# A change to a kernel

A Trainium2 kernel in Tile. Each change is traced through the code before it is run; then its result is given, and at the end why.

## The inputs

From the reference program:

~~~python
D_MODEL = 1024
BATCH = 1
SEQ = 512
DEPTH = 1
D_FF = 2816
RMS_EPS = 1e-6
N_DIR = 2
D_HYENA = 512
HYENA_ORDER = 2
HYENA_BANDS = 16
HYENA_EMB = 2 * HYENA_BANDS + 1
HYENA_FFN = 64
HYENA_MIN_DECAY = abs(math.log(1e-2)) / 1.5
HYENA_MAX_DECAY = abs(math.log(1e-2)) / 0.3
FILTER_EPS = 1e-6
D_RWKV = 512
RWKV_HEAD = 64
RWKV_HEADS = D_RWKV // RWKV_HEAD
DECAY_LORA = 64
AAA_LORA = 64
GATE_LORA = 160
GN_EPS = 64e-5
N_HY_IN = 3 * D_HYENA
N_RW_IN = 3 * D_RWKV + N_DIR * (DECAY_LORA + AAA_LORA) + GATE_LORA
N_GATE = 2 * D_MODEL
N_IN = N_HY_IN + N_RW_IN + N_GATE
DEPTH_2 = 2
N_A = DEPTH_2 // 2
N_B = DEPTH_2 - N_A
A_HEADS = 8
A_QK_DIM = D_MODEL // 2 // A_HEADS
A_V_DIM = D_MODEL // A_HEADS
A_QK_W = A_HEADS * A_QK_DIM
A_V_W = A_HEADS * A_V_DIM
A_IN_WIDTH = 2 * A_QK_W + A_V_W + 2 * A_HEADS + A_V_W
A_CHUNK = 128
B_HEADS = 8
B_Q_LORA = 384
B_KV_LORA = 256
B_NOPE = 128
B_ROPE = 64
B_V = 128
B_QBLOCK = 128
ROPE_THETA = 10000.0
D_FF_2 = 4 * D_MODEL
EPS = 1e-6
def setup_inputs(seed=0):
    out = dict(first_inputs(seed))
    for name, value in second_inputs(seed + 1).items():
        if name != "x":
            out[name + "_2"] = value
    return out
def setup_inputs(seed=0):
    import zlib
    import numpy as np
    out = dict(_drawn_inputs(seed))
    spreads = {}
    factors = {'rw_w2': 3.657,
     'rw_k_k': 5.124,
     'rw_k_a': 3.487,
     'rw_ln_w': 4.85,
     'rw_ln_b': 8.0,
     'ffn2_norm': 3.066,
     'norm_g_2': 3.071,
     'a_head_g_2': 8.0,
     'kv_ada_b_2': 3.66,
     'kv_norm_g_2': 8.0,
     'kv_latent_g_2': 8.0,
     'b_q_latent_g_2': 8.0}
    for name, (base, spread) in spreads.items():
        noise = np.random.default_rng([zlib.crc32(name.encode()), seed]).standard_normal(out[name].shape)
        drawn = base * np.exp(spread * noise) if base else spread * noise
        out[name] = __import__('jax').numpy.asarray(drawn.astype(out[name].dtype))
    for name, factor in factors.items():
        out[name] = (out[name] * factor).astype(out[name].dtype)
    return out
~~~

## The kernel

This version passes the check below. Parts that the changes do not touch are left out, as marked.

~~~python
import itertools
import math
from contextlib import ExitStack
import numpy as np
import concourse.bacc as bacc
import concourse.bass as bass
import concourse.tile as tile
from concourse import mybir
from concourse.bass_utils import run_bass_kernel_spmd
F32 = mybir.dt.float32
F32R = mybir.dt.float32r
I32 = mybir.dt.int32
AF = mybir.ActivationFunctionType
ALU = mybir.AluOpType
AX = mybir.AxisListType
PSUM = bass.MemoryType.PSUM
DRAM = bass.MemoryType.DRAM
EXP_HALF = math.exp(-0.5)
TWO_PI = 2.0 * math.pi
EVEN_ODD = np.concatenate([np.arange(0, 512, 2), np.arange(1, 512, 2)])
HALVES = (slice(0, 256), slice(256, 512))
_VECS = [
# ... lines 23 to 27 left out
_COL = {}
# ... lines 29 to 32 left out
N_COLS = _n
_CST = [
# ... lines 35 to 37 left out
_CS = {}
# ... lines 39 to 42 left out
N_CST = _n
N_EARLY = _CS["inv"]
def _columns(v):
    v = np.asarray(v).reshape(-1)
    pad = -len(v) % 128
    if pad:
        v = np.concatenate([v, np.zeros(pad, v.dtype)])
    return v.reshape(-1, 128).T
def _pad_cols(w, n):
    return np.concatenate([w, np.zeros(w.shape[:-1] + (n - w.shape[-1],), w.dtype)], axis=-1)
def _blocks(w):
    k, m = w.shape
    return np.ascontiguousarray(w.reshape(k // 128, 128, m // 128, 128).transpose(2, 1, 0, 3))
def _flat(w):
    b = _blocks(w)
    return np.ascontiguousarray(b.transpose(1, 0, 2, 3).reshape(128, -1, 128))
def _wide(w):
    k, m = w.shape
    return np.ascontiguousarray(w.reshape(k // 256, 2, 128, m // 512, 512).transpose(3, 0, 2, 1, 4))
def _constants():
    c = np.zeros((128, N_CST), np.float64)
    def put(name, v):
        v = np.asarray(v)
        c[: v.shape[0], _CS[name]: _CS[name] + v.shape[1]] = v
    i = np.arange(128)
    put("ident", np.eye(128))
    put("blk", (i[:, None] // 64 == i[None] // 64))
    same = i[:, None] // 64 == i[None] // 64
    put("tri", np.concatenate([
        same & (i[:, None] <= i[None]), same & (i[:, None] >= i[None])], 1))
    s, t = i[:, None] % 64, np.arange(64)[None]
    sign = np.where(i[:, None] < 64, -1.0, 1.0)
    put("mab", np.concatenate([sign * (s < t), sign * (s > t)], 1))
    put("mrb", np.concatenate([s <= t, s >= t], 1))
    put("i64", s == t)
    put("negt", -(EVEN_ODD / 511.0).reshape(4, 128).T)
    put("inv", np.tile((10000.0 ** (-np.arange(32) / 32.0))[:, None], (4, 1)))
    put("sgn", np.where(i // 32 % 2 == 0, -1.0, 1.0)[:, None])
    put("cmask", i[:, None] <= i[None])
    put("cneg", np.where(i[None] <= i[:, None], 0.0, -1e30))
    f, n = np.arange(256)[None], EVEN_ODD[:, None]
    half = TWO_PI * (f + 0.5) * (n + 0.5) / 1024.0
    whole = TWO_PI * (f + 0.5) * n / 1024.0
    d = [z.reshape(4, 128, 256) for z in (np.cos(half), np.sin(half), np.cos(whole), np.sin(whole))]
    d += [z.T.reshape(2, 128, 512) for z in (np.cos(half), np.sin(half))]
    d = np.stack([z.transpose(1, 0, 2).reshape(128, 1024) for z in d])
    pos = EVEN_ODD.astype(np.float32)
# ... lines 90 to 94 left out
def _arrays(p):
# ... lines 96 to 104 left out
    a["w_in"] = _blocks(np.concatenate([_pad_cols(w_in[:, 1536:3488], 2048), w_in[:, :1536], w_in[:, 3488:]], 1))
    for n in ("hy_out", "rw_out", "w_out"):
        a[n] = _blocks(f[n])
    a["hw1"] = np.concatenate([f["hy_ffn_w1"], f["hy_ffn_b1"][None]])
# ... lines 109 to 134 left out
    a["b_out"] = _blocks(f["b_w_out_2"][0])
    a["mlp1"] = np.stack([_blocks(w) for w in f["mlp_w1_2"]])
    a["mlp2"] = np.stack([_blocks(w) for w in f["mlp_w2_2"]])
    a["ada"] = np.concatenate([
# ... lines 139 to 151 left out
class _Pool:
    def __init__(s, K, name, side):
        s.K = K
        s.cm = K.tc.tile_pool(name=name, bufs=1, side=side, reuse_waits="tile")
        s.pool = s.cm.__enter__()
    def t(s, tag, bufs=1, dt=F32, shape=(128, 512)):
        s.K.n += 1
        return s.pool.tile(list(shape), dt, name=f"{tag}{s.K.n}", tag=tag, bufs=bufs)
    def pair(s, tag, bufs=1):
        t = s.t(tag, bufs, F32R, (128, 2, 512))
        return t[:, 0, :], t[:, 1, :]
    def load(s, tag, bufs, src, rows=128):
        t = s.t(tag, bufs)
        s.K.nc.sync.dma_start(t[0:rows, :], src)
        return t
    def close(s):
        s.cm.__exit__(None, None, None)
def _run(steps):
    for _ in steps:
        pass
def _step(side, n):
    for _ in range(n):
        next(side, None)
class _Kernel:
    NRAW, NW, NHOLD, NMM, NSM = 3, 3, 5, 4, 4
    def __init__(s, tc, nc, a, ctx):
        s.tc, s.nc, s.a, s.n = tc, nc, a, 0
        s.cp = ctx.enter_context(tc.tile_pool(name="const", bufs=1))
        s.pp = ctx.enter_context(tc.tile_pool(name="ps", bufs=1, space=PSUM))
        s.dp = ctx.enter_context(tc.tile_pool(name="dr", bufs=1, space=DRAM))
# ... lines 182 to 190 left out
    def mm(s):
        s.n += 1
        return s.pp.tile([128, 512], F32, name=f"mm{s.n}", tag="mm", bufs=s.NMM)
    def sm(s):
        s.n += 1
        return s.pp.tile([128, 512], F32, name=f"sm{s.n}", tag="sm", bufs=s.NSM)
    def const(s, shape, dt=F32):
        s.n += 1
        return s.cp.tile(list(shape), dt, name=f"c{s.n}")
    def dram(s, shape, dt=F32):
        s.n += 1
        return s.dp.tile(list(shape), dt, name=f"d{s.n}")
    def pool(s, name, side="left"):
        return _Pool(s, name, side)
    def col(s, name, k=0):
        o = _COL[name] + k
        return s.cols[:, o:o + 1]
    def cs(s, name, lo=0, hi=None):
        w, o, c = dict(_CST)[name], _CS[name], s.cst
        if o >= N_EARLY:
            o, c = o - N_EARLY, s.cst2
        return c[:, o + lo:o + (w if hi is None else hi)]
    def late(s, X):
        s.cst2 = X.t("cst2", shape=(128, N_CST - N_EARLY))
        s.nc.scalar.dma_start(s.cst2[:, :], s.a["cst"][:, N_EARLY:])
    def wload(s, ap, hold=False):
        nc = s.nc
        k = ap.shape[1]
        raw = s.wp.t("wr", s.NRAW, F32, (128, 8, 128))
        hi, lo = [(s.hp if hold else s.wp).t(n, s.NHOLD if hold else s.NW, F32R, (128, 8, 128)) for n in ("wh", "wl")]
        nc.sync.dma_start(raw[:, 0:k, :], ap)
        nc.scalar.copy(hi[:, 0:k, :], raw[:, 0:k, :])
        nc.vector.tensor_tensor(lo[:, 0:k, :], raw[:, 0:k, :], hi[:, 0:k, :].bitcast(F32), ALU.subtract)
        return hi, lo
    def split(s, src, pair, scale=None):
        nc = s.nc
        hi, lo = pair
        if scale is None:
            nc.scalar.copy(hi, src)
            nc.vector.tensor_tensor(lo, src, hi.bitcast(F32), ALU.subtract)
        else:
            nc.scalar.activation(hi, src, AF.Copy, scale=scale)
            nc.vector.scalar_tensor_tensor(lo, src, scale, hi.bitcast(F32), ALU.mult, ALU.subtract)
        return pair
    def mac(s, ps, w, x, start, stop):
        nc = s.nc
        (whi, wlo), (xhi, xlo) = w, x
        nc.tensor.matmul(ps, whi, xhi, start=start, stop=False)
        nc.tensor.matmul(ps, whi, xlo, start=False, stop=False)
        nc.tensor.matmul(ps, wlo, xhi, start=False, stop=stop)
    def linear(s, ps, ap, xs):
        n = ap.shape[1]
        parts = -(-n // 8)
        step = -(-n // parts)
        ws = [s.wload(ap[:, i:min(i + step, n)]) for i in range(0, n, step)]
        for k in range(n):
            hi, lo = ws[k // step]
            s.mac(ps, (hi[:, k % step, :], lo[:, k % step, :]), xs[k], k == 0, k == n - 1)
    def columns(s, blocks, xs, put):
        for m, ap in enumerate(blocks):
            ps = s.mm()
            s.linear(ps[:, :], ap, xs)
            put(m, slice(0, 512), ps[:, :])
    def weights(s):
        s.n += 1
        s.gp = s.pool(f"xg{s.n}", "right")
        s.xg, s.rg = [s.gp.pair("xg", 8) for _ in range(8)], s.gp.t("rg")
        s.wp = s.pool(f"w{s.n}", "right")
    def unweights(s):
        s.wp.close()
        s.gp.close()
    def hold(s, side="right"):
        s.n += 1
        s.hp = s.pool(f"hold{s.n}", side)
    def unhold(s):
        s.hp.close()
    def project(s, blocks, xs, put, then):
        ws = []
        for ts in HALVES:
            for m, ap in enumerate(blocks):
                if len(ws) == m:
                    ws.append(s.wload(ap, m < s.NHOLD))
                ps, (hi, lo) = s.mm(), ws[m]
                for k in range(len(xs)):
                    s.mac(ps[:, ts], (hi[:, k, :], lo[:, k, :]), [z[:, ts] for z in xs[k]], k == 0, k == len(xs) - 1)
                put(m, ts, ps[:, ts])
            then(ts)
    def lead(s, blocks, xs, hold=True, between=None):
        ws = [s.wload(ap, hold) for ap in blocks]
        ps = [s.mm() if hold and i < s.NMM else s.sm() for i in range(len(blocks))]
        for ts in HALVES:
            for k in range(len(xs)):
                for (hi, lo), p in zip(ws, ps):
                    s.mac(p[:, ts], (hi[:, k, :], lo[:, k, :]), [z[:, ts] for z in xs[k]], k == 0, k == len(xs) - 1)
            if between and ts == HALVES[0]:
                between()
        return ps
    def flat(s, ap):
        n, w = ap.shape[1], None
        for i in range(n):
            if i % 8 == 0:
                w = s.wload(ap[:, i:min(i + 8, n)])
            yield w[0][:, i % 8, :], w[1][:, i % 8, :]
    def wide(s, ap, xs):
        nc = s.nc
        kc = ap.shape[1]
        for n in range(ap.shape[0]):
            ps = [s.mm() for _ in range(4)]
            for i in range(kc):
                whi, wlo = [w.rearrange("p a b -> p (a b)").rearrange("p (k m) -> p k m", k=2) for w in s.wload(
                    ap[n, i].rearrange("p k (a b) -> p (k a) b", a=4))]
                for j in range(2):
                    k = 2 * i + j
                    for t in range(4):
                        ts = slice(128 * t, 128 * t + 128)
                        s.mac(ps[t][:, :], (xs[k][0][:, ts], xs[k][1][:, ts]), (whi[:, j, :], wlo[:, j, :]),
                              k == 0, k == 2 * kc - 1)
            for t in range(4):
                yield n, t, ps[t]
    def rstd(s, P, acc, n, eps=0, ones=None, tag="rs"):
        nc = s.nc
        ps = s.sm()
        nc.tensor.matmul(ps[:, :], s.ones[:, :] if ones is None else ones, acc[:, :], start=True, stop=True)
        r = P.t(tag)
        nc.scalar.activation(r[:, :], ps[:, :], AF.Sqrt, scale=1.0 / n, bias=s.eps[:, eps:eps + 1])
        nc.vector.reciprocal(r[:, :], r[:, :])
        return r
    def sumsq(s, P, acc, src, tag="sq"):
        nc = s.nc
        sq = P.t(tag, 2)
        nc.scalar.activation(sq[:, :], src, AF.Square)
        if acc is not None:
            nc.gpsimd.tensor_tensor(sq[:, :], acc[:, :], sq[:, :], ALU.add)
        return sq
    def squares(s, P, xs, ts, n, out):
        nc, acc = s.nc, [None, None]
        for k, x in enumerate(xs):
            q, eng = k % 2, (nc.vector, nc.gpsimd)[k % 2]
            sq = P.t("sa" if acc[q] is None else "sq", 4, shape=(128, 256))
# ... lines 330 to 335 left out
        ps = s.sm()
        acc = [t for t in acc if t is not None]
        for i, t in enumerate(acc):
            nc.tensor.matmul(ps[:, 0:256], s.ones[:, :], t[:, :], start=i == 0, stop=i == len(acc) - 1)
        nc.scalar.activation(out, ps[:, 0:256], AF.Sqrt, scale=1.0 / n, bias=s.eps[:, 0:1])
        nc.vector.reciprocal(out, out)
    def prep(s, P, x, gname):
        def half(ts):
            for k in range(8):
                s.split(x[k][:, ts], [z[:, ts] for z in s.xg[k]], s.col(gname, k))
            _run(s.squares(P, x, ts, 1024, s.rg[:, ts]))
        return half
    def normed(s, P, x, gname):
        nc, rs = s.nc, s.rg
        def half(ts):
            _run(s.squares(P, x, ts, 1024, rs[:, ts]))
            for k in range(8):
                t = P.t("g2", 3, shape=(128, 256))
                nc.vector.scalar_tensor_tensor(t[:, :], x[k][:, ts], s.col(gname, k), rs[:, ts], ALU.mult, ALU.mult)
                s.split(t[:, :], [z[:, ts] for z in s.xg[k]])
        return half
    def shifted(s, P, x, rs, mods, ts):
        nc = s.nc
        for k in range(8):
            t = P.t("g2", 3, shape=(128, 256))
            sc, sh = mods[0][:, k:k + 1], mods[1][:, k:k + 1]
            hi, lo = [z[:, ts] for z in s.xg[k]]
            nc.vector.scalar_tensor_tensor(t[:, :], x[k][:, ts], sc, rs[:, ts], ALU.mult, ALU.mult)
            nc.scalar.activation(hi, t[:, :], AF.Identity, bias=sh)
            nc.vector.scalar_tensor_tensor(lo, t[:, :], sh, hi.bitcast(F32), ALU.add, ALU.subtract)
    def modulated(s, P, x, mods):
        rs = P.t("rs", 2)
        def half(ts):
            _run(s.squares(P, x, ts, 1024, rs[:, ts]))
            s.shifted(P, x, rs, mods, ts)
        return rs, half
    def residual(s, P, x, y, gcol, ts):
        nc = s.nc
        rs = P.t("rs", 2)
        _run(s.squares(P, y, ts, 1024, rs[:, ts]))
        for k in range(8):
            t = P.t("g2", 3, shape=(128, 256))
            nc.vector.scalar_tensor_tensor(t[:, :], y[k][:, ts], gcol[:, k:k + 1], rs[:, ts], ALU.mult, ALU.mult)
            (nc.vector, nc.gpsimd)[k % 3 == 0].tensor_tensor(x[k][:, ts], x[k][:, ts], t[:, :], ALU.add)
    def mlp(s, X, x, l, gcol, follow, beside=None):
        nc, a = s.nc, s.a
        hs = s.xg
        first = s.lead([a["mlp1"][l, f] for f in range(5)], hs)
        s.unhold()
        P = s.pool(f"mlp{l}")
        y = [P.t("y", 8) for _ in range(8)]
        side = iter(beside() if beside else ())
        for q in range(4):
            h = []
            for f in range(8 * q, 8 * q + 8):
                if f < len(first):
                    ps = first[f]
                else:
                    ps = s.sm() if f == len(first) else s.mm()
                    s.linear(ps[:, :], a["mlp1"][l, f], hs)
                t = P.t("r", 3)
                nc.scalar.activation(t[:, :], ps[:, :], AF.Relu)
                nc.gpsimd.tensor_tensor(t[:, :], t[:, :], t[:, :], ALU.mult)
                h.append(s.split(t[:, :], P.pair("h", 8)))
                _step(side, 2 if f > 7 else 0)
            def put(m, ts, ps):
                if q == 0:
                    nc.scalar.copy(y[m][:, ts], ps)
                else:
                    nc.vector.tensor_tensor(y[m][:, ts], y[m][:, ts], ps, ALU.add)
                _step(side, 2)
            w = [a["mlp2"][l, m, :, 8 * q:8 * q + 8] for m in range(8)]
            if q < 3:
                s.columns(w, h, put)
            else:
                for _ in side:
                    pass
                s.hold()
                out, after = follow()
                def then(ts):
                    s.residual(X, x, y, gcol, ts)
                    after(ts)
                s.project(w, h, put, then)
        P.close()
        return out
    def ffn(s, X, x, wgu, wdn, follow, beside=None, rate=2, first=None, groups=(8, 7, 7)):
        nc, xg, rs = s.nc, s.xg, s.rg
        f0, first = 0, first or s.lead([wgu[f, j] for f in range(2) for j in range(2)], xg)
        s.unhold()
        P = s.pool("ffn")
        side = iter(beside() if beside else ())
        for n in groups:
            h = []
            for f in range(f0, f0 + n):
                if 2 * f < len(first):
                    pg, pu = first[2 * f:2 * f + 2]
                else:
                    pg, pu = [s.sm() if 2 * f == len(first) else s.mm() for _ in range(2)]
                    s.linear(pg[:, :], wgu[f, 0], xg)
                    s.linear(pu[:, :], wgu[f, 1], xg)
                t1, t2 = P.t("g", 2), P.t("up", 2)
                nc.vector.tensor_tensor(t1[:, :], pg[:, :], rs[:, :], ALU.mult)
                nc.scalar.activation(t1[:, :], t1[:, :], AF.Silu)
                nc.vector.tensor_tensor(t2[:, :], pu[:, :], rs[:, :], ALU.mult)
                nc.gpsimd.tensor_tensor(t1[:, :], t1[:, :], t2[:, :], ALU.mult)
                h.append(s.split(t1[:, :], P.pair("h", max(groups))))
                _step(side, rate if f > 5 else 0)
            def put(m, ts, ps):
                nc.vector.scalar_tensor_tensor(x[m][:, ts], ps, 0.5, x[m][:, ts], ALU.mult, ALU.add)
                _step(side, rate)
            w = [wdn[m, :, f0:f0 + n] for m in range(8)]
            f0 += n
            if f0 < 22:
                s.columns(w, h, put)
            else:
                for _ in side:
                    pass
                s.hold()
                out, after = follow()
                s.project(w, h, put, after)
        P.close()
        return out
def _reduce(K, ang, n):
    nc = K.nc
    big = 12582912.0
    nc.vector.tensor_scalar(n, ang, 1.0 / TWO_PI, big, ALU.mult, ALU.add)
    nc.vector.tensor_scalar(n, n, big, None, ALU.subtract)
    c1 = 6.28125
    c2 = float((np.array([TWO_PI - c1], np.float32).view(np.uint32) & np.uint32(0xFFFFF000)).view(np.float32)[0])
    c3 = float(np.float32(TWO_PI - c1 - c2))
    for c in (c1, c2, c3):
        nc.vector.scalar_tensor_tensor(ang, n, -c, ang, ALU.mult, ALU.add)
def _sin(K, ang):
    lim = 3.1415925
    K.nc.vector.tensor_scalar(ang, ang, lim, -lim, ALU.min, ALU.max)
    K.nc.scalar.activation(ang, ang, AF.Sin)
def _dft(K, P, j, shape, width=1536):
    raw = P.t("kt", shape=(128, width))[:, 0:1024]
    K.nc.sync.dma_start(raw, K.a["dft"][j])
    pair = [P.t(f"dft{j}", 2, F32R, (128, 1024)) for _ in range(2)]
    K.split(raw, [t[:, :] for t in pair])
    return [t.rearrange("p (k n) -> p k n", k=shape) for t in pair]
def _filters(K, kd):
    nc, a = K.nc, K.a
    P = K.pool("filters", "right")
# ... lines 481 to 485 left out
    ps = K.sm()
# ... lines 487 to 492 left out
    ps = K.sm()
# ... lines 494 to 500 left out
    for o in range(2):
        for hf in range(2):
# ... lines 503 to 510 left out
            for m in range(4):
# ... lines 512 to 524 left out
                for op in (ALU.add, ALU.subtract):
                    t = P.t("pqr", 2, shape=(128, 256))
                    nc.gpsimd.tensor_tensor(t[:, :], e[:, 0, :], e[:, 1, :], op)
                    pr = P.t("pq", 8, F32R, (128, 2, 256))
                    pq.append(K.split(t[:, :], (pr[:, 0, :], pr[:, 1, :])))
                yield
            yield
# ... lines 532 to 541 left out
            for f in range(2):
                eo = []
                for e in range(2):
                    ps = K.sm()
                    for ri, mat in enumerate((c0, s0)):
                        for m in range(2):
                            K.mac(ps[:, 256 * ri:256 * ri + 256], [z[:, 2 * e + m, 128 * f:128 * f + 128] for z in mat],
                                  pq[2 * (2 * e + m) + ri], m == 0, m == 1)
                    eo.append(ps)
                od, kt = P.t("od"), P.t("kt", shape=(128, 1536)).rearrange("p (j r c) -> p j r c", j=2, r=3)
                nc.scalar.copy(od[:, :], eo[1][:, :])
                for j, op in enumerate((ALU.add, ALU.subtract)):
                    nc.vector.tensor_tensor(kt[:, j, 0:2, :], eo[0].rearrange("p (r c) -> p r c", r=2),
                                            od.rearrange("p (r c) -> p r c", r=2), op)
# ... lines 556 to 561 left out
def _win_rest(K, P, ud, gd):
    nc, a = K.nc, K.a
    for m in range(12):
        ps = K.mm()
        K.linear(ps[:, :], a["w_in"][16 + m], K.xg)
        u = P.t("u", 2)
        nc.scalar.activation(u[:, :], ps[:, :], AF.Identity, scale=K.col("hcw", 12 + m), bias=K.col("hcb", m))
# ... lines 569 to 571 left out
    for m in range(16):
        ps = K.mm()
        K.linear(ps[:, :], a["w_in"][28 + m], K.xg)
        u = P.t("u", 2)
        nc.scalar.activation(u[:, :], ps[:, :], AF.Sigmoid)
        nc.sync.dma_start(gd[m], u[:, :])
def _hyena(K, P, D, mats, ud, kd, yd):
# ... lines 579 to 581 left out
    def zpair():
        Q, bufs = next(ring)
        t = Q.t("zt", bufs, F32R, (128, 2, 256))
        return t[:, 0, :], t[:, 1, :]
    def tok(src):
        for tt in range(4):
            ps = K.mm()
            o = 256 * (tt % 2) + tt // 2
            for p in range(2):
                nc.tensor.transpose(ps[:, 128 * p:128 * p + 128], src[p][:, o:o + 255:2], K.cs("ident"))
            yield tt, ps[:, 0:256]
    def spectrum(o, hf, zt):
        out = []
        for f in range(2):
# ... lines 596 to 599 left out
            for e in range(2):
                ps = K.mm()
                for ri, mat in enumerate((cm, sn)):
                    for k in range(2):
                        K.mac(ps[:, 256 * ri:256 * ri + 256], [z[:, 2 * e + k, 128 * f:128 * f + 128] for z in mat],
                              zt[2 * e + k], k == 0, k == 1)
                eo.append(ps)
# ... lines 607 to 626 left out
    def values(hf):
        u = D.t("kt", shape=(128, 1024)).rearrange("p (h t) -> p h t", h=2)
        for p in range(2):
            nc.sync.dma_start(u[:, p, :], ud[8 + 2 * hf + p])
        return [u[:, p, :] for p in range(2)]
# ... lines 632 to 665 left out
    for _ in range(4):
        for z in steps:
            next(z, None)
def _c8(x):
    return x.rearrange("p (c t) -> p c t", c=8)
def _rwkv_in(K, P1, F, first, order, rd, sd):
    nc, a = K.nc, K.a
    c0 = F.t("c0", shape=(128, 16))
# ... lines 674 to 709 left out
    def __init__(s, d):
        s.d = d
        s.order = list(range(8)) if d == 0 else list(range(7, -1, -1))
        s.b1, b2 = (0, 1) if d == 0 else (1, 0)
        s.r1, s.r2 = slice(32 * s.b1, 32 * s.b1 + 32), slice(32 * b2, 32 * b2 + 32)
def _rwkv_front(K, P, F, D, td, ad, rd, kd):
# ... lines 716 to 724 left out
    for p in range(4):
        r, k, kk = [F.load(n, 1, rd[j + p])[:, :] for n, j in (("lr", 0), ("lk", 4), ("lkk", 16))]
        ps = K.sm()
# ... lines 728 to 751 left out
        A, B = P.t("ar", 4, shape=(128, 8, 2, 64)), P.t("bk", 4, shape=(128, 8, 2, 64))
# ... lines 753 to 767 left out
        for c2 in range(2):
            for hh in range(2):
# ... lines 770 to 777 left out
                for g, n, o in ((ga, "mab", 0), (gr, "mrb", 64)):
                    nc.vector.tensor_tensor(g[:, us, :], pv[:, :, o:o + 64], K.cs(n, 64 * d, 64 * d + 64)
                                            .unsqueeze(1).to_broadcast([128, 4, 64]), ALU.mult)
        D.ga.append(ga)
        D.gr.append(gr)
        for b in range(2):
            nc.sync.dma_start(dm[b, 16 * p:16 * p + 16].rearrange("u s t -> s u t"),
# ... lines 785 to 801 left out
def _rwkv_back(K, P, D, rd, y0):
    nc, a, d, r1, r2 = K.nc, K.a, D.d, D.r1, D.r2
    vts, bts = [], []
    for p in range(4):
# ... lines 806 to 817 left out
        ps = K.sm()
# ... lines 819 to 821 left out
        ps = K.sm()
# ... lines 823 to 828 left out
            def u8(x):
                return x.rearrange("p (u t) -> p u t", u=8)
# ... lines 831 to 862 left out
        for c in range(8):
            for hh in range(2):
                hs = slice(64 * hh, 64 * hh + 64)
                u = 2 * c + hh
                nc.tensor.matmul(pz[hs, 64 * c:64 * c + 64], ga[0:64, u, :], gr[0:64, u, :], start=True, stop=True)
                nc.tensor.matmul(pm[hs, 64 * c:64 * c + 64], ga[0:64, u, :], bt[0:64, u, :], start=True, stop=True)
        nc.vector.tensor_tensor(A[:, :, 1, :], _c8(pz[:, :]), A[:, :, 1, :], ALU.add)
        nc.vector.tensor_tensor(A[:, :, 0, :], _c8(pm[:, :]), K.cs("i64").unsqueeze(1).to_broadcast([128, 8, 64]), ALU.add)
        vts.append(vt)
        bts.append(bt)
    st = [[None] for _ in range(4)]
    for n, c in enumerate(D.order[:-1]):
        for p in range(4):
            ps = K.sm()
            for hh in range(2):
                hs = slice(64 * hh, 64 * hh + 64)
                u = 2 * c + hh
                nc.tensor.matmul(ps[hs, 0:64], bts[p][:, u, :], vts[p][:, u, :], start=True, stop=n == 0)
                if n:
                    nc.tensor.matmul(ps[hs, 0:64], D.ar[p][hs, c, 0, :], st[p][n][hs, :], start=False, stop=True)
            z = P.t(f"st{p}", 7, shape=(128, 64))
            nc.vector.tensor_scalar(z[:, :], ps[:, 0:64], D.pc[:, 8 * p + c:8 * p + c + 1], None, ALU.mult)
            st[p].append(z)
    for p in range(4):
        ps = K.sm()
        for n, c in enumerate(D.order):
            for hh in range(2):
                hs = slice(64 * hh, 64 * hh + 64)
                u = 2 * c + hh
                nc.tensor.matmul(ps[hs, 64 * c:64 * c + 64], vts[p][:, u, :], D.gr[p][:, u, :], start=True, stop=n == 0)
                if n:
                    nc.tensor.matmul(ps[hs, 64 * c:64 * c + 64], st[p][n][hs, :], D.ar[p][hs, c, 1, :],
                                     start=False, stop=True)
        y = P.t("t1")
        if d == 0:
# ... lines 898 to 903 left out
def _rwkv_tail(K, T, p, y, rd, sd, kd):
# ... lines 905 to 912 left out
    ps = K.sm()
# ... lines 914 to 917 left out
    ps = K.sm()
    nc.tensor.matmul(ps[:, :], br[:, :], kr[:, :], start=True, stop=True)
    nc.vector.tensor_tensor(v[:, :], ps[:, :], v[:, :], ALU.mult)
    ps, r = K.sm(), T.t("rv", 2, shape=(128, 8))
# ... lines 922 to 925 left out
    gate = K.sm()
    nc.tensor.matmul(gate[:, :], g0[:, 128 * p:128 * p + 128], s0[:, :], start=True, stop=False)
    nc.tensor.matmul(gate[:, :], g1[0:32, 128 * p:128 * p + 128], s1[0:32, :], start=False, stop=True)
    ps = K.sm()
    for j in range(4):
# ... lines 931 to 936 left out
    nc.vector.tensor_tensor(z[:, :], z[:, :], gate[:, :], ALU.mult)
    K.split(z[:, :], K.xg[4 + p])
def _mixer(K, xd, kd):
    nc, a = K.nc, K.a
    gd, ud, yh, y0, rd, sd, kr = [K.dram([n, 128, 512]) for n in (16, 12, 4, 4, 20, 2, 4)]
    order = (12, 13, 4, 0, 8, 5, 1, 9, 6, 2, 10, 7, 3, 11, 14, 15)
    first = K.lead([a["w_in"][m] for m in order[:5]], K.xg)
    K.unhold()
    P1, R, F = K.pool("win", "right"), K.pool("rwkv"), K.pool("front")
    low = _rwkv_in(K, P1, F, first, order, rd, sd)
    fwd, bwd = _Dir(0), _Dir(1)
    _rwkv_front(K, R, F, fwd, *low, rd, kr)
    for _ in _rwkv_back(K, R, fwd, rd, y0):
# ... lines 950 to 952 left out
    D = K.pool("dft")
    mats = [_dft(K, D, j, 4, 1024) for j in range(2)]
    _win_rest(K, P1, ud, gd)
    P1.close()
    K.unweights()
    C = K.pool("conv", "right")
    _hyena(K, C, D, mats, ud, kd, yh)
    C.close()
    D.close()
    T = K.pool("tail")
    K.weights()
    M1 = K.pool("merge1", "right")
    for p in range(4):
        K.split(M1.load("g", 8, yh[p])[:, :], K.xg[p])
    def gated(P, j, m, name, bufs):
        g = P.load("g", bufs, gd[8 * j + m])
        ps = K.mm()
        K.linear(ps[:, :], a[name][m], K.xg[4 * j:4 * j + 4])
        nc.vector.tensor_tensor(g[:, :], g[:, :], ps[:, :], ALU.mult)
        return g
    for p, y in _rwkv_back(K, R, bwd, rd, y0):
        _rwkv_tail(K, T, p, y, rd, sd, kr)
    hy = [gated(M1, 0, m, "hy_out", 8) for m in range(8)]
    T.close()
    R.close()
    X = K.pool("x")
    K.hold("left")
    M = K.pool("merge2")
    x = [X.load("x", 8, xd[k]) for k in range(8)]
    merged = []
    for m in range(8):
        g = gated(M, 1, m, "rw_out", 3)
        nc.vector.tensor_tensor(g[:, :], g[:, :], hy[m][:, :], ALU.add)
        merged.append(K.split(g[:, :], K.xg[m] if m < 4 else M.pair("merged", 4)))
    M1.close()
    def put(m, ts, ps):
        nc.vector.tensor_tensor(x[m][:, ts], x[m][:, ts], ps, ALU.add)
    half = K.prep(X, x, "g2")
    K.project([a["w_out"][m] for m in range(8)], merged, put, half)
    M.close()
    return x, X
def _rotary(K, Y, P):
    nc = K.nc
    K.sin, K.cos = Y.t("sin"), Y.t("cos")
    sin, cos, pi = K.sin[:, :], K.cos[:, :], P.t("acc", 4, dt=I32)
    nc.sync.dma_start(pi[:, :], K.a["pos"].to_broadcast([128, 512]))
    nc.vector.tensor_copy(sin, pi[:, :])
    nc.vector.tensor_scalar(sin, sin, K.cs("inv"), None, ALU.mult)
    _reduce(K, sin, P.t("acc", 4)[:, :])
    nc.vector.tensor_scalar(cos, sin, 0.5, None, ALU.mult)
    _sin(K, sin)
    _sin(K, cos)
    nc.scalar.activation(cos, cos, AF.Square)
    nc.vector.tensor_scalar(cos, cos, -2.0, 1.0, ALU.mult, ALU.add)
    nc.vector.tensor_scalar(sin, sin, K.cs("sgn"), None, ALU.mult)
def _ada(K, X, mods, layer, Y=None):
    nc, a = K.nc, K.a
    P = K.pool(f"ada{layer}", "right")
    o = _COL["c"]
    cond = P.t("cond", shape=(128, 8))
    nc.scalar.activation(cond[:, :], K.cols[:, o:o + 8], AF.Silu)
    base, groups = (0, 3) if layer == 0 else (12, 4)
    rd = K.dram([4 * groups, 512])
    for g4 in range(groups):
        accs = []
        for j in range(4):
            acc = P.t("acc", 4)
            for k in range(8):
                if k % 2 == 0:
                    w = P.t("ada", 3, shape=(128, 2, 512))
                    nc.sync.dma_start(w[:, :, :], a["ada"][base + 4 * g4 + j, :, k:k + 2])
                c = cond[:, k:k + 1]
                if k == 0:
                    nc.vector.tensor_scalar(acc[:, :], w[:, 0, :], c, None, ALU.mult)
                else:
                    nc.vector.scalar_tensor_tensor(acc[:, :], w[:, k % 2, :], c, acc[:, :], ALU.mult, ALU.add)
                if k % 2:
                    yield
            accs.append(acc)
        ps = K.sm()
        for j in range(4):
# ... lines 1034 to 1046 left out
    def part(i):
        return raw[:, 8 * i:8 * i + 8]
    def times(x, g, plus):
        t = X.t("modc", 9, shape=(128, 8))
        nc.vector.scalar_tensor_tensor(t[:, :], x, plus, K.cols[:, g:g + 8], ALU.add, ALU.mult)
        return t
    n = _COL["ng"] + 32 * layer
    mods.append((times(part(1), n, 1.0), part(0), times(part(2), n + 8, 0.0),
                 times(part(4), n + 16, 1.0), part(3), times(part(5), n + 24, 0.0)))
    if layer == 1:
        mods.append((times(part(7), _COL["kvg"], 1.0), part(6)))
def _mlstm(K, X, x, gcol, follow):
    nc, a = K.nc, K.a
    hs = K.xg
    first = K.lead([a["aw_g"][0]] + [a["aw_qk"][m] for m in range(4)], hs)
    K.unhold()
    P = K.pool("mlstm")
    ps = first[0]
    ig, lf, e, mn = P.t("mx", 2), P.t("wt", 2), P.t("mx", 2), P.t("wt", 2)
    fs = slice(32, 40)
# ... lines 1067 to 1070 left out
    nc.scalar.activation(e[fs, :], e[fs, :], AF.Ln, bias=1.0)
    nc.vector.tensor_scalar(mn[fs, :], lf[fs, :], 0.0, None, ALU.min)
    nc.vector.tensor_tensor(mn[fs, :], mn[fs, :], e[fs, :], ALU.subtract)
    lft = P.t("lft", shape=(128, 4, 8))
# ... lines 1075 to 1107 left out
    for m in range(8):
        if m < 4:
            ps = first[1 + m]
        else:
            ps = K.mm()
            K.linear(ps[:, :], a["aw_qk"][m], hs)
        t = P.t("qk", 8)
        nc.scalar.activation(t[:, :], ps[:, :], AF.Copy, scale=1.0 if m < 4 else 0.125)
        qk.append(t)
    vt = [P.t("v", 4, shape=(128, 8, 129)) for _ in range(4)]
    for t in range(4):
        nc.gpsimd.memset(vt[t][:, :, 128:129], 1.0)
    for n, t, ps in K.wide(a["aw_v"], hs):
        nc.scalar.copy(vt[t][:, 4 * n:4 * n + 4, 0:128], ps.rearrange("p (h e) -> p h e", h=4))
    og = []
    for m in range(8):
        ps = K.mm()
        K.linear(ps[:, :], a["aw_o"][m], hs)
        t = P.t("og", 8)
        nc.scalar.activation(t[:, :], ps[:, :], AF.Sigmoid)
        og.append(t)
    hn = [P.t("hn", 4, shape=(128, 8, 128)) for _ in range(4)]
    def finish(h0, n, small):
        den, ssq, sc = [small[:, i, 0:n, :] for i in range(3)]
        nc.vector.tensor_tensor(den, den, ent[:, h0:h0 + n, :], ALU.max)
        nc.vector.reciprocal(den, den)
        nc.vector.tensor_tensor(sc, den, den, ALU.mult)
        nc.vector.tensor_tensor(sc, sc, ssq, ALU.mult)
        nc.scalar.activation(sc, sc, AF.Sqrt, scale=1.0 / 128, bias=K.eps[:, 0:1])
        nc.vector.reciprocal(sc, sc)
        nc.vector.tensor_tensor(sc, sc, den, ALU.mult)
        for i in range(n):
            h, ps = h0 + i, K.sm()
            for t in range(4):
                nc.vector.tensor_scalar(hn[t][:, h, :], hn[t][:, h, :], sc[:, i, t:t + 1], None, ALU.mult)
                nc.tensor.transpose(ps[:, 128 * t:128 * t + 128], hn[t][:, h, :], K.cs("ident"))
            t2 = P.t("t2", 2)
            nc.vector.scalar_tensor_tensor(t2[:, :], ps[:, :], K.col("hg", h), og[h][:, :], ALU.mult, ALU.mult)
            K.split(t2[:, :], K.xg[h])
    def scores(h):
        hp = slice(64 * (h % 2), 64 * (h % 2) + 64)
        q, k = qk[h // 2], qk[4 + h // 2]
        pb = K.sm()
        nc.tensor.matmul(pb[:, :], sel[:, h, :], mp[:, :], start=True, stop=True)
        ss = []
        for j in range(4):
            o = 128 * j
            ps = K.mm()
            nc.tensor.matmul(ps[:, o:512], k[hp, o:o + 128], q[hp, o:512], start=True, stop=True)
            wt, st = P.t("wt", 2), P.t(f"ss{j}", 2, shape=(128, 512 - o))
            nc.scalar.activation(wt[:, o:512], pb[:, o:512], AF.Exp, scale=-1.0, bias=gt[:, j, h:h + 1])
            nc.vector.scalar_tensor_tensor(st[:, :], wt[:, o:512], 1.0, ps[:, o:512], ALU.min, ALU.mult)
            nc.gpsimd.tensor_tensor(st[:, 0:128], st[:, 0:128], K.cs("cmask"), ALU.mult)
            ss.append(st)
        return ss
    groups, ss, small = {0: 3, 3: 3, 6: 2}, scores(0), None
    for h in range(8):
        nxt = scores(h + 1) if h < 7 else None
        done = None
        if h in groups:
            done = (h0, groups[h0], small) if h else None
            h0, small = h, P.t("small", 2, shape=(128, 3, 4, 4))
        for t in range(4):
            ps = K.sm()
            for j in range(t + 1):
                nc.tensor.matmul(ps[:, 0:129], ss[j][:, 128 * (t - j):128 * (t - j) + 128], vt[j][:, h, :],
                                 start=j == 0, stop=j == t)
            nc.scalar.copy(hn[t][:, h, :], ps[:, 0:128])
            nc.scalar.activation(small[:, 0, h - h0, t:t + 1], ps[:, 128:129], AF.Abs)
            sq = P.t("sqh", 2, shape=(128, 128))
            nc.scalar.activation(sq[:, :], hn[t][:, h, :], AF.Square, accum_out=small[:, 1, h - h0, t:t + 1])
        ss = nxt
        if done:
            finish(*done)
    finish(h0, groups[h0], small)
    P.close()
    return _out(K, X, x, a["aw_out"], gcol, follow)
def _out(K, X, x, w, gcol, follow):
    P = K.pool("out")
    y = [P.t("y", 8) for _ in range(8)]
    K.hold()
    def put(m, ts, ps):
        K.nc.scalar.copy(y[m][:, ts], ps)
    out, after = follow()
    def then(ts):
        K.residual(X, x, y, gcol, ts)
        after(ts)
    K.project([w[m] for m in range(8)], K.xg, put, then)
    P.close()
    return out
def _mla(K, X, x, rs, mods, gcol, follow):
    nc, a = K.nc, K.a
    kva = K.lead([a["kv_a"][m] for m in (2, 3, 0, 1)], K.xg)
    for ts in HALVES:
        K.shifted(X, x, rs, mods, ts)
    K.unhold()
    P = K.pool("mla")
    def rotate(pa, pb, out):
        t = P.t("pe", 3)
        nc.vector.tensor_tensor(out, pa, K.cos[:, :], ALU.mult)
        nc.vector.tensor_tensor(t[:, :], pb, K.sin[:, :], ALU.mult)
        nc.gpsimd.tensor_tensor(out, out, t[:, :], ALU.add)
    def latent(products, gname, out):
        n, cs, rs = len(products), [], P.t("rl")
        for ps in products:
            t = P.t("lat", 3)
            nc.scalar.copy(t[:, :], ps[:, :])
            cs.append(t)
        stats = [K.squares(X, cs, ts, 128 * n, rs[:, ts]) for ts in HALVES]
        for z in stats:
            next(z)
        yield
        for z in stats:
            _run(z)
        for m in range(n):
            nc.vector.scalar_tensor_tensor(cs[m][:, :], cs[m][:, :], K.col(gname, m), rs[:, :], ALU.mult, ALU.mult)
            t = P.t("pt", 2, F32R, (128, 1280)) if n == 2 else P.t("latp", 3, F32R, (128, 1024))
            out.append(K.split(cs[m][:, :], (t[:, 0:512], t[:, 512:1024])))
    kr = P.t("kr")
    rotate(kva[0][:, :], kva[1][:, :], kr[:, :])
    ckv, cq = [], []
    steps = latent(kva[2:], "klg", ckv)
    next(steps)
    qa = K.lead([a["q_a"][m] for m in range(3)], K.xg, False, lambda: _run(steps))
    steps = latent(qa, "qlg", cq)
    next(steps)
    kn, w = [], K.flat(a["kv_n"])
    for h in range(8):
        ps = K.mm()
        for k in range(2):
            K.mac(ps[:, :], next(w), ckv[k], k == 0, k == 1)
        t = P.t("kn", 8)
        nc.scalar.copy(t[:, :], ps[:, :])
        kn.append(t)
        if h == 7:
            _run(steps)
    vt = [P.t("v", 4, shape=(128, 1024)) for _ in range(4)]
    for n, t, ps in K.wide(a["kv_v"], ckv):
        nc.scalar.copy(vt[t][:, 512 * n:512 * n + 512], ps[:, :])
    qn, w = [], K.flat(a["q_b"])
    for h in range(8):
        ps = K.mm()
        for k in range(3):
            K.mac(ps[:, :], next(w), cq[k], k == 0, k == 2)
        t = P.t("qn", 8)
        nc.scalar.copy(t[:, :], ps[:, :])
        qn.append(t)
    qa, qr = [], []
    for m in range(8):
        ps = K.mm()
        for k in range(3):
            K.mac(ps[:, :], next(w), cq[k], k == 0, k == 2)
        if m < 4:
            t = P.t("qr", 4)
            nc.scalar.copy(t[:, :], ps[:, :])
            qr.append(t)
        else:
            t = qr[m - 4]
            rotate(t[:, :], ps[:, :], t[:, :])
    scale = 192.0 ** -0.5
    def probabilities(h):
# ... lines 1269 to 1271 left out
        for t in range(4):
            n, ts = 128 * t + 128, slice(128 * t, 128 * t + 128)
            ps = K.mm()
            nc.tensor.matmul(ps[:, 0:n], qn[h][:, ts], kn[h][:, 0:n], start=True, stop=False)
            nc.tensor.matmul(ps[:, 0:n], qr[h // 2][hp, ts], kr[hp, 0:n], start=False, stop=True)
            nc.vector.tensor_tensor(ps[:, ts], ps[:, ts], K.cs("cneg"), ALU.add)
            mx, sm = P.t("mxs", 4, shape=(128, 1)), P.t("sum", 4, shape=(128, 1))
# ... lines 1279 to 1283 left out
            nc.vector.tensor_scalar(pe[:, :], pe[:, :], sm[:, :], None, ALU.mult)
            out.append(pe)
        return out
    nxt = probabilities(0)
    for h in range(8):
# ... lines 1289 to 1297 left out
        ps = K.sm()
# ... lines 1299 to 1301 left out
        nc.scalar.copy(t2[:, :], ps[:, :])
        K.split(t2[:, :], K.xg[h])
    P.close()
    return _out(K, X, x, a["b_out"], gcol, follow)
def _program(tc, nc, a, out):
    with ExitStack() as ctx:
        K = _Kernel(tc, nc, a, ctx)
        mods = []
        K.weights()
        F = K.pool("x1")
        x = [F.t("x", 8) for _ in range(8)]
        K.hold()
        gu = a["ffn1_gu"]
        for ts in HALVES:
            for k in range(8):
                nc.sync.dma_start(x[k][:, ts], a["x"][k, :, ts])
            for k in range(8):
                K.split(x[k][:, ts], [z[:, ts] for z in K.xg[k]], K.col("g1", k))
            if ts == HALVES[0]:
                ws = [K.wload(gu[f, j], True) for f in range(2) for j in range(2)]
        stats = [K.squares(F, x, ts, 1024, K.rg[:, ts]) for ts in HALVES]
        for z in stats:
            next(z)
        first = [K.mm() for _ in ws]
        for ts, z in zip(HALVES, stats):
            for (hi, lo), p in zip(ws, first):
                for k in range(8):
                    K.mac(p[:, ts], (hi[:, k, :], lo[:, k, :]), [z[:, ts] for z in K.xg[k]], k == 0, k == 7)
            _run(z)
        def mixer():
            xd, half = K.dram([8, 128, 512]), K.normed(F, x, "gm")
            def after(ts):
                half(ts)
                for k in range(8):
                    nc.sync.dma_start(xd[k, :, ts], x[k][:, ts])
            return xd, after
        kd = K.dram([2, 2, 2, 128, 1536])
        xd = K.ffn(F, x, a["ffn1_gu"], a["ffn1_dn"], mixer, lambda: _filters(K, kd), 1, first)
        F.close()
        x, X = _mixer(K, xd, kd)
        K.late(X)
        def layer0():
            rs, half = K.modulated(X, x, mods[0])
            rf = X.t("rs", 2)
            def after(ts):
                _run(K.squares(X, x, ts, 1024, rf[:, ts]))
                for k in range(8):
                    nc.vector.scalar_tensor_tensor(x[k][:, ts], x[k][:, ts], K.col("gf", k), rf[:, ts], ALU.mult, ALU.mult)
                half(ts)
            return rs, after
        def layer1():
            return K.modulated(X, x, mods[2])
        def end():
            def after(ts):
                for k in range(8):
                    nc.sync.dma_start(out[k, :, ts], x[k][:, ts])
            return None, after
        K.ffn(X, x, a["ffn2_gu"], a["ffn2_dn"], layer0, lambda: _ada(K, X, mods, 0))
        _mlstm(K, X, x, mods[0][2], lambda: K.modulated(X, x, mods[0][3:5]))
        Y = K.pool("rotary")
# ... lines 1362 to 1364 left out
        K.mlp(X, x, 1, mods[1][5], end)
        K.unhold()
        X.close()
        K.unweights()
def kernel(**inputs):
    a = _arrays(inputs)
    nc = bacc.Bacc("TRN2", target_bir_lowering=False, num_devices=1)
    aps = {k: nc.dram_tensor(k, v.shape, mybir.dt.from_np(v.dtype), kind="ExternalInput").ap() for k, v in a.items()}
    out = nc.dram_tensor("out", (8, 128, 512), F32, kind="ExternalOutput").ap()
    with tile.TileContext(nc) as tc:
        _program(tc, nc, aps, out)
    r = run_bass_kernel_spmd(nc, [a], core_ids=[0])
    y = np.asarray(r.results[0]["out"]).reshape(1024, 512)
    return np.ascontiguousarray(y.T)[None]
~~~

## The check

Each version is built for the chip and then run in the instruction-level simulator with its race detector on. The run must end, and the outputs must be finite and agree with the reference within bounds. A version can fail by a data race, a semaphore race, a deadlock, NaN or inf, wrong values, a read of memory that it has not written, or a refusal by the build. The simulator fills memory that was never written with NaN and refuses most reads of bytes that still belong to an earlier tile. Tile gives a tile its slot at its first write; tiles of one tag take their slots in the order in which the code first writes them, while other ready work may be reordered; a deadlock over slots is found when the kernel is built.

## Change 1, to the kernel above

~~~diff
--- before.py
+++ after.py
@@ -238,11 +238,11 @@
         nc.tensor.matmul(ps, whi, xhi, start=start, stop=False)
         nc.tensor.matmul(ps, whi, xlo, start=False, stop=False)
         nc.tensor.matmul(ps, wlo, xhi, start=False, stop=stop)
-    def linear(s, ps, ap, xs):
+    def linear(s, ps, ap, xs, hold=False):
         n = ap.shape[1]
         parts = -(-n // 8)
         step = -(-n // parts)
-        ws = [s.wload(ap[:, i:min(i + step, n)]) for i in range(0, n, step)]
+        ws = [s.wload(ap[:, i:min(i + step, n)], hold) for i in range(0, n, step)]
         for k in range(n):
             hi, lo = ws[k // step]
             s.mac(ps, (hi[:, k % step, :], lo[:, k % step, :]), xs[k], k == 0, k == n - 1)
@@ -264,19 +264,24 @@
         s.hp = s.pool(f"hold{s.n}", side)
     def unhold(s):
         s.hp.close()
-    def project(s, blocks, xs, put, then):
+    def project(s, blocks, xs, put, then, early=0):
         ws = []
         for ts in HALVES:
-            for m, ap in enumerate(blocks):
-                if len(ws) == m:
-                    ws.append(s.wload(ap, m < s.NHOLD))
-                ps, (hi, lo) = s.mm(), ws[m]
+            m = 0
+            while m < len(blocks):
+                n = (early or 2) if len(ws) < (early or 2) else 1
+                while len(ws) < m + n:
+                    ws.append(s.wload(blocks[len(ws)], len(ws) >= early if early else len(ws) < s.NHOLD))
+                ps = [s.mm() for _ in range(n)]
                 for k in range(len(xs)):
-                    s.mac(ps[:, ts], (hi[:, k, :], lo[:, k, :]), [z[:, ts] for z in xs[k]], k == 0, k == len(xs) - 1)
-                put(m, ts, ps[:, ts])
+                    for p, (hi, lo) in zip(ps, ws[m:m + n]):
+                        s.mac(p[:, ts], (hi[:, k, :], lo[:, k, :]), [z[:, ts] for z in xs[k]], k == 0, k == len(xs) - 1)
+                for p in ps:
+                    put(m, ts, p[:, ts])
+                    m += 1
             then(ts)
-    def lead(s, blocks, xs, hold=True, between=None):
-        ws = [s.wload(ap, hold) for ap in blocks]
+    def lead(s, blocks, xs, hold=True, between=None, early=0):
+        ws = [s.wload(ap, hold and i >= early) for i, ap in enumerate(blocks)]
         ps = [s.mm() if hold and i < s.NMM else s.sm() for i in range(len(blocks))]
         for ts in HALVES:
             for k in range(len(xs)):
@@ -380,8 +385,7 @@
     def mlp(s, X, x, l, gcol, follow, beside=None):
         nc, a = s.nc, s.a
         hs = s.xg
-        first = s.lead([a["mlp1"][l, f] for f in range(5)], hs)
-        s.unhold()
+        first = s.lead([a["mlp1"][l, f] for f in range(5)], hs, early=s.NW)
         P = s.pool(f"mlp{l}")
         y = [P.t("y", 8) for _ in range(8)]
         side = iter(beside() if beside else ())
@@ -392,7 +396,9 @@
                     ps = first[f]
                 else:
                     ps = s.sm() if f == len(first) else s.mm()
-                    s.linear(ps[:, :], a["mlp1"][l, f], hs)
+                    s.linear(ps[:, :], a["mlp1"][l, f], hs, f < 8)
+                    if f == 7:
+                        s.unhold()
                 t = P.t("r", 3)
                 nc.scalar.activation(t[:, :], ps[:, :], AF.Relu)
                 nc.gpsimd.tensor_tensor(t[:, :], t[:, :], t[:, :], ALU.mult)
@@ -988,7 +994,7 @@
     def put(m, ts, ps):
         nc.vector.tensor_tensor(x[m][:, ts], x[m][:, ts], ps, ALU.add)
     half = K.prep(X, x, "g2")
-    K.project([a["w_out"][m] for m in range(8)], merged, put, half)
+    K.project([a["w_out"][m] for m in range(8)], merged, put, half, 2)
     M.close()
     return x, X
 def _rotary(K, Y, P):
@@ -1192,7 +1198,7 @@
     def then(ts):
         K.residual(X, x, y, gcol, ts)
         after(ts)
-    K.project([w[m] for m in range(8)], K.xg, put, then)
+    K.project([w[m] for m in range(8)], K.xg, put, then, K.NW)
     P.close()
     return out
 def _mla(K, X, x, rs, mods, gcol, follow):
~~~

### Trace

1. The hunks, in order.
 - `linear` gains `hold=False`, passed to `wload`. It selects pool `hp` or `wp`, tags "wh" and "wl".
 - `project` gains `early=0`. The first visit takes `early or 2` blocks as a group, later visits take one. The hold flag becomes `len(ws) >= early` when `early` is set, else `len(ws) < s.NHOLD`. Several "mm" tiles are written in an interleaved k loop.
 - `lead` gains `early=0`; blocks below `early` go to `wp`.
 - `mlp` calls `lead(..., early=s.NW)` and drops the immediate `s.unhold()`.
 - `mlp`'s `linear` gets `f < 8`, and `unhold` moves to `f == 7`.
 - `_mixer` passes `early` 2 for "w_out".
 - `_out` passes `early` `K.NW`.

2. Slot counts. `NRAW, NW, NHOLD, NMM, NSM = 3, 3, 5, 4, 4`. In `wload`, hi and lo come from `(s.hp if hold else s.wp).t(n, s.NHOLD if hold else s.NW, ...)`. So `hp` has 5 slots each of "wh" and "wl", and `wp` has 3 of each. `project` reads every block in both halves, so all 8 split weights must live at once; 5 + 3 is exactly 8, leaving none spare.

3. `linear` by itself. In `mlp`, `a["mlp1"][l, f]` is 1024 rows in blocks of 128, so n = 8, parts = 1, step = 8, and one `wload` of 8 k-blocks results. The (128, 8, 128) tile fits. All other callers keep `hold=False`.

4. `project` with `early=0` (the `ffn` and `mlp` calls). First visit: m = 0, `len(ws)` = 0, so n = 2 and blocks 0 and 1 load with hold True. Two "mm" tiles are made, and each gets its own chain with start at k = 0. `put` runs for m = 0 and 1, ending at m = 2. From then n = 1: blocks 2, 3, 4 are held, and 5, 6, 7 go to `wp`. That is 5 held and 3 in `wp`. On the second half `len(ws)` = 8, so n = 1, and `ws[m:m + 1]` selects the right weight each time. Could the interleaved chains disturb each other's written-bits? Each "mm" tile is [128, 512] F32, 2 KiB per partition, one whole bank, and the Trainium skill's PSUM page limits a starting matmul's clear to the output's own bank. The two chains sit in different banks. A later half's start clears the bits of its own newly assigned tile only, after its predecessor has been read. This path closes.

5. `project` with `early = K.NW = 3` (`_out`). First visit n = 3: blocks 0, 1, 2 have `len(ws) >= 3` False and go to `wp`, filling its 3 slots. Blocks 3 to 7 are held: 5 tiles in 5 slots. Three "mm" tiles are used of 4. The split is 3 + 5 = 8, so every weight has a slot through both halves. `put`, `residual` and `after` make no `wload` in the printed code. No excess here.

6. `project` with `early = 2` (`_mixer`, "w_out", 8 blocks). First visit: n = 2, blocks 0 and 1 get hold False and go to `wp` ("wh" 2 of 3 slots). At m = 2, `len(ws)` = 2, `2 >= 2` is True, block 2 is held. Likewise blocks 3, 4, 5, 6, 7. The held blocks are 2, 3, 4, 5, 6, 7: six tiles. The hold pool has `s.NHOLD` = 5 slots per tag. Does anything free a slot before block 7 is loaded?

7. Following that question. Held tile number six is block 7's hi, first written by `nc.scalar.copy(hi[...], raw[...])`. It can take only a slot released by an earlier "wh" tile of `hp`; tiles of a tag are first written in code order, and blocks 2 to 6 have taken the five. Each of those is read again in the second half, where `ws[m:m + n]` at m = 2 to 6 feeds `ps[:, 256:512]`. The earliest possible release is therefore block 2's, after the second-half matmuls at m = 2.

8. Might the scheduler move those second-half matmuls ahead of first-half m = 7, breaking the cycle? Each visit makes a fresh tile with `s.mm()`, tag "mm". The first-half m = 7 tile comes before the second-half m = 0, 1 and 2 tiles in that tag, and tiles of one tag are first written in code order. The second-half m = 2 tile cannot be first written until the first-half m = 7 tile is. That one's first write is a matmul with `whi` of block 7. So block 7's weight waits for the second-half m = 2 matmul, which waits for the first-half m = 7 matmul, which waits for block 7's weight. The cycle does not depend on timing.

9. Could the hold pool be larger in this call? `_mixer` opens it by `K.hold("left")`, which changes only the side. Part of `__init__` is left out, but the class constants are printed, and the old rule `m < s.NHOLD` with three left for `NW` agrees with 5. Nothing else uses `hp` between that `hold` and the `project`: `gated` calls `K.linear` with hold False. The spare `wp` slot stays unused by this `project`.

10. The remaining `mlp` change. `lead` with `early=3` puts f = 0, 1, 2 in `wp` and f = 3, 4 in `hp`; `linear` at f = 5, 6, 7 adds three held, five after `lead`'s start. Earlier `_out` tiles release after their second-half matmuls, which precede in code. `unhold` at f = 7 comes before any `_step(side, ...)` with a positive count, and `beside()` generators start only on `next`, so a pool "ada" on the right opens after `hp` closes. `hp` beside the "mlp" pool already coexists at q = 3 through `s.hold()`. The f = 0 to 2 readers in `lead` precede the next `wp` loads, those of the `mlp2` blocks at the end of q = 0, so those slots recycle.

11. Weighing. Only step 6 to 8 gives a fault: six held tiles live across both halves in five slots, in the "w_out" projection. The cycle is certain on every schedule, and the building of the kernel, which assigns slots, should meet it before any value is computed. The forecast is a deadlock over the `hp` slots of tag "wh" (and equally "wl").

Verdict before the run: it deadlocks (chance of passing: 3 in 100).

### Result

The version deadlocked.

~~~text
DeadlockException: Deadlock detected!
Tile wh1700_9896 (needed by I-9899, InstTensorCopy from kernel.py::222) is waiting for a slot of tag 'wh' of pool 'hold1618' (bufs=5); all of that tag's slots are held by wh1680_9736, wh1684_9768, wh1688_9800, wh1692_9832, wh1696_9864.
Tile wr1736_10236 (needed by I-10239, InstDMACopy from kernel.py::221) is waiting for a slot of tag 'wr' of pool 'w1373' (bufs=3); all of that tag's slots are held by wr1699_9895, wr1730_10224, wr1733_10230.
Tile ada1878_11243 (needed by I-11244, InstDMACopy from kernel.py::1029) is waiting for a slot of tag 'ada' of pool 'ada0' (bufs=3); all of that tag's slots are held by ada1871_11199, ada1872_11203, ada1877_11239.
If the tiles on a line above must be live at the same time, raise bufs= for their tag or give some of them another tag.
  line 1380, in kernel: with tile.TileContext(nc) as tc:
~~~

## Trying a fix

Step 6 found this fault: wh1700 is block 7's hi of "w_out", and the five holders, wh1680 to wh1696, are blocks 2 to 6 in hold1618. The wr1736 and ada1878 lines are likely followers. Passing `K.NW` leaves five held blocks and fills the spare `wp` slot.

~~~diff
--- before.py
+++ after.py
@@ -995,5 +995,5 @@
         nc.vector.tensor_tensor(x[m][:, ts], x[m][:, ts], ps, ALU.add)
     half = K.prep(X, x, "g2")
-    K.project([a["w_out"][m] for m in range(8)], merged, put, half, 2)
+    K.project([a["w_out"][m] for m in range(8)], merged, put, half, K.NW)
     M.close()
     return x, X
~~~

Blocks 0 to 2 take the three `wp` slots, after the readers of the `gated` weights, and blocks 3 to 7 take the five held slots. The first group uses three of four "mm" tiles. No pool grows, so space is unchanged. A risk remains that the deadlock hid a fault in `mlp`, where `hp` now stays open beside the new pool until `f == 7`; the printed order of opening and closing supports it. Chance of passing: 88 in 100.

The patched version passed the check.

The run confirms that the deadlock is gone and that the `mlp` hunks pass beside the patch; no run tested those hunks alone, and the patched version was not run on a chip. The patch removes the fault itself: five held blocks need five slots, and three blocks need the three slots of `wp`. It gives up only the group of two in "w_out": the first group is now three blocks. The other printed caller that gives `project` an `early`, `_out`, already passes `K.NW`.

## Why change 1 failed

The rule that decides the case comes from the code and from the message: tiles of one tag that must be live together cannot outnumber its `bufs`, and `project` reads all its weights again in the second half. Before the change `m < s.NHOLD` capped the held blocks at five and left three for `wp`, whatever the caller. With `len(ws) >= early`, the argument decides the split, so with eight blocks 3 is the one value other than 0 that fits both pools; 0 keeps the old split.

On a chip. The build stops while the instructions are being ordered, so no program exists and nothing reaches a chip.

The trace in hindsight. The forecast was right. Steps 6 to 8 decided it, and their count and their order of the "mm" tiles hold. Step 9's inference about the size of the hold pool is settled by `bufs=5`. Step 5's split for `_out` is not named in the message, and the patched version keeps it and passes. Step 10's account of `mlp` rested partly on left-out lines of `_program`, since the `mlp` call with a `beside` is not printed; the patched version keeps those `mlp` lines. No second fault showed.

To carry over. When a change moves which tiles of a loop go to which of two pools, count the tiles live at once in each pool for every value the callers pass, and compare each count with that tag's `bufs`.
